# A change to a kernel

A Trainium2 kernel in Tile for eight cores. Each change is traced through the code before it is run; then its result is given, and at the end why.

## The inputs

From the reference program:

~~~python
D_MODEL = 1024
BATCH = 1
SEQ = 1024
DEPTH = 2
GRID_W = 64
CTX_LEN = 256
N_HEADS = 8
N_KV_HEADS = 2
HEAD_DIM = 64
GROUP = N_HEADS // N_KV_HEADS
ATTN_W = N_HEADS * HEAD_DIM
KV_W = N_KV_HEADS * HEAD_DIM
SHORT_W = 512
SHORT_K = 3
CONF_W = 512
CONF_K = 31
N_BRANCH = 3
Q_BLOCK = 128
ROPE_THETA = 10000.0
RMS_EPS = 1e-6
LN_EPS = 1e-5
SPLIT_SIZES = (ATTN_W, KV_W, KV_W, ATTN_W,
               SHORT_W, SHORT_W, SHORT_W, SHORT_W,
               CONF_W, CONF_W, CONF_W,
               N_BRANCH * D_MODEL)
D_IN = sum(SPLIT_SIZES)
K_LO = ATTN_W
V_HI = ATTN_W + 2 * KV_W
kernel_name = "hybrid_gqa_shortconv_conformer_dit_block"
_drawn_inputs = setup_float32
def setup_float32(seed: int = 0) -> dict:
    key = jax.random.key(0)
    ks = jax.random.split(key, 24)
    f32 = jnp.float32
    beta = (8.0 * DEPTH) ** -0.25
    def nrm(k, shape, scale):
        return jax.random.normal(k, shape, f32) * scale
    return {
        "x": nrm(ks[0], (BATCH, SEQ, D_MODEL), 1.0),
        "c": nrm(ks[1], (BATCH, D_MODEL), 1.0),
        "ctx": nrm(ks[2], (BATCH, CTX_LEN, D_MODEL), 1.0),
        "c_ctx": nrm(ks[3], (D_MODEL,), 1.0),
        "w_mod": nrm(ks[4], (DEPTH, D_MODEL, 3 * D_MODEL), D_MODEL ** -0.5),
        "b_mod": nrm(ks[5], (DEPTH, 3 * D_MODEL), 0.02),
        "w_in": nrm(ks[6], (DEPTH, D_MODEL, D_IN), D_MODEL ** -0.5),
        "q_gain": 1.0 + nrm(ks[7], (DEPTH, HEAD_DIM), 0.02),
        "k_gain": 1.0 + nrm(ks[8], (DEPTH, HEAD_DIM), 0.02),
        "w_proj_attn": nrm(ks[9], (DEPTH, ATTN_W, D_MODEL), beta * ATTN_W ** -0.5),
        "w_short_conv": nrm(ks[10], (DEPTH, SHORT_K, SHORT_W), SHORT_K ** -0.5),
        "w_proj_short": nrm(ks[11], (DEPTH, SHORT_W, D_MODEL), beta * SHORT_W ** -0.5),
        "w_conf_dw": nrm(ks[12], (DEPTH, CONF_K, CONF_W), CONF_K ** -0.5),
        "b_conf_dw": nrm(ks[13], (DEPTH, CONF_W), 0.02),
        "conf_ln_g": 1.0 + nrm(ks[14], (DEPTH, CONF_W), 0.02),
        "conf_ln_b": nrm(ks[15], (DEPTH, CONF_W), 0.02),
        "w_proj_conf": nrm(ks[16], (DEPTH, CONF_W, D_MODEL), beta * CONF_W ** -0.5),
        "b_proj_conf": nrm(ks[17], (DEPTH, D_MODEL), 0.02),
        "w_out": nrm(ks[18], (DEPTH, D_MODEL, D_MODEL), beta * D_MODEL ** -0.5),
        "post_ln_g": 1.0 + nrm(ks[19], (DEPTH, D_MODEL), 0.02),
        "post_ln_b": nrm(ks[20], (DEPTH, D_MODEL), 0.02),
    }
def setup_float32(seed=0):
    import zlib
    import numpy as np
    out = dict(_drawn_inputs(seed))
    spreads = {}
    factors = {'ctx': 8.0,
     'c_ctx': 6.027,
     'b_mod': 6.147,
     'q_gain': 8.0,
     'k_gain': 8.0,
     'b_conf_dw': 8.0,
     'conf_ln_g': 58.661,
     'conf_ln_b': 53.441,
     'b_proj_conf': 35.364}
    for name, (base, spread) in spreads.items():
        noise = np.random.default_rng([zlib.crc32(name.encode()), seed]).standard_normal(out[name].shape)
        drawn = base * np.exp(spread * noise) if base else spread * noise
        out[name] = __import__('jax').numpy.asarray(drawn.astype(out[name].dtype))
    for name, factor in factors.items():
        out[name] = (out[name] * factor).astype(out[name].dtype)
    return out
def setup_inputs():
    return {k: jnp.asarray(v).astype(jnp.bfloat16) for k, v in setup_float32(0).items()}
~~~

## The kernel

This version passes the check below. Parts that the changes do not touch are left out, as marked.

~~~python
import numpy as np
import ml_dtypes
import concourse.bass as bass
from concourse import mybir
BF = mybir.dt.bfloat16
F32 = mybir.dt.float32
I32 = mybir.dt.int32
AF = mybir.ActivationFunctionType
OP = mybir.AluOpType
AX = mybir.AxisListType
GROUPS = [list(range(8))]
ALPHA = (2.0 * 2) ** 0.25
O_Q, O_KV, O_ZA, O_SB, O_SC, O_SH, O_ZS, O_CA, O_CG, O_ZC, O_G = (
    0, 512, 768, 1280, 1792, 2304, 2816, 3328, 3840, 4352, 4864)
KA, KVV, KC, KVC, KL, KW = 0, 256, 386, 450, 482, 546
def input_shard_spec():
    r = ("core_a", "core_b", "hbm")
    return {
        "x": (None, r, None),
        "ctx": (None, r, None),
        "w_mod": (None, None, r),
        "b_mod": (None, r),
    }
C_ID, C_PERM, C_1, C_MK, C_BLK, C_M32, C_N = 0, 128, 256, 259, 263, 265, 297
def _consts():
    p = np.arange(128)
    c = np.zeros((128, C_N), np.float32)
    c[:, C_ID:C_ID + 128] = np.eye(128)
    c[p, C_PERM + (p ^ 16)] = 1.0
    for i in range(3):
        c[:, C_1 + i] = 1.0 / (512 << i)
    for i in range(4):
        c[i, C_MK + i] = -1.0
        c[64 + i, C_MK + i] = -1.0
    c[p, C_BLK + p // 64] = 0.5 / 64
    c[p, C_M32 + p % 32] = 1.0
    return c.astype(ml_dtypes.bfloat16)
def _rope():
    n = np.arange(1024)
    fr = 10000.0 ** (-np.arange(16) / 16.0)
    tab = np.zeros((8, 128, 256), np.float32)
    for f in range(128):
        d = f % 64
        pos = (n // 64) if d < 32 else (n % 64)
        ang = pos * fr[d % 16]
        sgn = -1.0 if (d % 32) < 16 else 1.0
        tab[:, f, 0:128] = np.cos(ang).reshape(8, 128)
        tab[:, f, 128:256] = (sgn * np.sin(ang)).reshape(8, 128)
    return tab
def kernel(tc, ins, outs):
    nc = tc.nc
    V, S, G, PE = nc.vector, nc.scalar, nc.gpsimd, nc.tensor
    out = outs[0]
    const_d = nc.inline_tensor(_consts(), name="kconst")
    rope_d = nc.inline_tensor(_rope(), name="krope")
    pid_s = nc.sync.partition_id()
    pid_v = nc.vector.partition_id()
    from contextlib import ExitStack
    st = ExitStack()
    with st:
        P1 = st.enter_context(tc.sbuf_pool(name="persist", bufs=1))
        W2 = st.enter_context(tc.sbuf_pool(name="work2", bufs=2))
        WP = st.enter_context(tc.sbuf_pool(name="weights", bufs=1))
        PP = st.enter_context(tc.psum_pool(name="pproj", bufs=3))
        PS = st.enter_context(tc.psum_pool(name="patt", bufs=3))
        PO = st.enter_context(tc.psum_pool(name="pacc", bufs=2))
        RING = 12 * 8192
        ring = [0, 0]
        def wtile(shape):
            n = 2 * int(np.prod(shape[1:]))
            off = ring[1] if ring[1] + n <= RING else 0
            ring[0] += 1
            ring[1] = off + n
            i = ring[0]
            return WP.tile(shape, BF, name=f"w{i}", tag=f"w{i}", offset=off)
        chain = []
        mods = []
        def wdma(out_, in_, depth=3):
            h = out_.shape[1] // 2
            for a in (0, h):
                d = nc.sync.dma_start(out=out_[:, a:a + h], in_=in_[:, a:a + h])
                if len(chain) == 6:
                    tc.add_manual_dep(d.ins, mods[0].ins.name, mybir.DependencyInfo(mybir.DependencyClass.Sync, mybir.DependencyReason.DATA), reason="modulation first")
                if len(chain) >= depth:
                    tc.add_manual_dep(d.ins, chain[-depth].ins.name, mybir.DependencyInfo(mybir.DependencyClass.Sync, mybir.DependencyReason.DATA), reason="queue depth")
                chain.append(d)
        def pproj(dt=F32, n=512):
            return PP.tile([128, n], dt, name="pp", tag="pp")
        c_rows = P1.tile([22, 128], BF, name="c_rows")
        nc.sync.dma_start(out=c_rows[0:8, :], in_=ins["c"][0].rearrange("(k p) -> k p", p=128))
        S.dma_start(out=c_rows[8:16, :], in_=ins["c_ctx"].rearrange("(k p) -> k p", p=128))
        S.dma_start(out=c_rows[16:22, :], in_=ins["b_mod"].rearrange("l (c p) -> (l c) p", p=128))
        cst = P1.tile([128, C_N], BF, name="cst")
        S.dma_start(out=cst[:], in_=const_d[:, :])
        wm0 = wtile([128, 8, 384])
        wdma(wm0[:, :, 0:384], ins["w_mod"][0].rearrange("(k p) n -> p k n", p=128))
        x_nat = P1.tile([128, 1024], BF, name="x_nat", tag="tA")
        ctx_nat = P1.tile([32, 1024], BF, name="ctx_nat", tag="tB")
        S.dma_start(out=x_nat[:], in_=ins["x"][0])
        S.dma_start(out=ctx_nat[:], in_=ins["ctx"][0])
        ident, perm = (cst[:, a:a + 128] for a in (C_ID, C_PERM))
        blk2 = cst[:, C_BLK:C_BLK + 2]
        prm = P1.tile([100, 128], BF, name="prm")
        row = 0
        R = {}
        for nm in ("q_gain", "k_gain"):
            R[nm] = row
            nc.sync.dma_start(out=prm[row:row + 2, :].rearrange("r (h d) -> r h d", h=2), in_=ins[nm][:, :].unsqueeze(1).to_broadcast([2, 2, 64]))
            row += 2
        rope = P1.tile([128, 256], F32, name="rope")
        dwr = []
        for l in range(2):
            t = P1.tile([128, 128], BF, name=f"dwr{l}")
            V.memset(t[:], 0.0)
            dwr.append(t)
        def load_params_a():
            nc.sync.dma_start(out=rope[:], in_=rope_d[bass.ds(pid_s, 1)].squeeze(0))
        def load_params_b():
            row = 4
            for nm, n in (("w_short_conv", 24), ("b_conf_dw", 8), ("conf_ln_g", 8), ("conf_ln_b", 8),
                          ("b_proj_conf", 16), ("post_ln_g", 16), ("post_ln_b", 16)):
                src = ins[nm]
                src = src.rearrange("l k (c p) -> (l k c) p", p=128) if nm == "w_short_conv" else \
                    src.rearrange("l (c p) -> (l c) p", p=128)
                nc.sync.dma_start(out=prm[row:row + n, :], in_=src)
                R[nm] = row
                row += n
        def load_dwr(l):
            w = ins["w_conf_dw"][l]
            for j in range(4):
                nm_ = 8 if j < 3 else 7
                nc.sync.dma_start(out=dwr[l][0:16 * nm_, 32 * j:32 * j + 32],
                                  in_=w[bass.ds(j, nm_, 4), :].rearrange("m (a i) -> m a i", i=32))
        def wchunk_cols(l, col, n):
            t = wtile([128, 8, n])
            wdma(t[:, :, 0:n], ins["w_in"][l].rearrange("(k p) n -> p k n", p=128)[:, :, col:col + n])
            return t
        pc = pproj(BF, 1024)
        PE.transpose(pc[:, 0:22], c_rows[:], ident[0:22, 0:22])
        cth = P1.tile([128, 16], F32, name="cth")
        S.activation(cth[:], pc[:, 0:16], AF.Tanh, scale=0.5)
        csi0 = P1.tile([128, 16], F32, name="csi0")
        V.scalar_tensor_tensor(csi0[:], cth[:], 1.0, pc[:, 0:16], OP.add, OP.mult)
        csi = P1.tile([128, 2, 16], BF, name="csi")
        V.tensor_scalar(csi[:, 0, :], csi0[:], 0.5, None, OP.mult)
        V.scalar_tensor_tensor(csi[:, 1, :], csi0[:], 0.5, csi[:, 0, :], OP.mult, OP.subtract)
        csk = P1.tile([128, 8, 4], BF, name="csk")
        V.tensor_copy(csk[:].rearrange("p k (s v) -> p s v k", s=2), csi[:].rearrange("p s (v k) -> p s v k", v=2))
        bmT = P1.tile([128, 6], F32, name="bmT")
        V.tensor_copy(bmT[:], pc[:, 16:22])
        modc = [P1.tile([128, 24, 2], F32, name=f"modc{l}") for l in range(2)]
        def mod_layer(l, wm):
            ps = pproj()
            for c in range(3):
                for k in range(8):
                    PE.matmul(ps[:, 4 * c:4 * c + 4], wm[:, k, 128 * c:128 * c + 128], csk[:, k, :], start=(k == 0), stop=(k == 7))
            pv = ps[:, 0:12].rearrange("p (c v) -> p c v", v=4)
            snd = P1.tile([128, 3, 2], F32, name=f"mod_tx{l}")
            V.tensor_tensor(snd[:], pv[:, :, 0:2], bmT[:, 3 * l:3 * l + 3].unsqueeze(2).to_broadcast([128, 3, 2]), OP.add)
            mods.append(V.tensor_tensor(snd[:], snd[:], pv[:, :, 2:4], OP.add))
            dst = modc[l][:].rearrange("p (r c) v -> p r (c v)", c=3)
            with tc.collective(replica_groups=GROUPS, shared_outs=[dst], sems=1, stream="mod") as cc:
                (rs,) = cc.sems
                inc = cc.remote_dma_broadcast_einops(dst, snd[:].rearrange("p c v -> p (c v)"), remote_sem=rs, repeat="R p c -> S p R c")
                cc.wait_inc(rs, inc, acquire=[dst])
        def mod_cols(l):
            V.tensor_scalar(modc[l][:, 8:16, :], modc[l][:, 8:16, :], 1.0, None, OP.add)
            V.tensor_scalar(modc[l][:, 16:24, :], modc[l][:, 16:24, :], 0.5, None, OP.mult)
        mod_layer(0, wm0)
        permf = P1.tile([128, 128], F32, name="permf")
        V.tensor_copy(permf[:], perm)
        qa = [P1.tile([128, 4, 160], BF, name=f"qa{g}") for g in range(2)]
        kvs = P1.tile([128, KW], BF, name="kvs")
        kvrx = P1.tile([128, 8, KW], BF, name="kvrx")
        vc = P1.tile([128, 2, 130], BF, name="vc")
        V.memset(kvs[:], 0.0)
        V.memset(kvs[64:68, 0:128], 1.0)
        V.memset(kvs[0:4, 128:256], 1.0)
        V.memset(kvs[64:68, KC:KC + 32], 1.0)
        V.memset(kvs[0:4, KC + 32:KC + 64], 1.0)
        for g in range(2):
            V.memset(qa[g][:], 0.0)
            V.memset(kvs[:, KVV + 65 * g + 64:KVV + 65 * g + 65], 2.0)
            V.memset(vc[:, :, 65 * g + 64:65 * g + 65], 2.0)
        hrx = P1.tile([128, 10, 256], BF, name="hrx")
        V.memset(hrx[:, 0, :], 0.0)
        V.memset(hrx[:, 9, :], 0.0)
        hs = P1.tile([128, 4, 64], BF, name="hs")
        V.memset(hs[:], 0.0)
        hp = P1.tile([128, 4, 224], BF, name="hp")
        V.memset(hp[:], 0.0)
        sp = P1.tile([128, 4, 164], BF, name="sp")
        xT = P1.tile([128, 8, 160], BF, name="xT", tag="xT")
        axT = P1.tile([128, 8, 160], BF, name="axT")
        for hf in range(2):
            px = pproj(BF, 1024)
            pxv = px[:, 0:640].rearrange("p (k n) -> p k n", n=160)
            for kk in range(4):
                k = 4 * hf + kk
                PE.transpose(pxv[:, kk, 0:128], x_nat[:, 128 * k:128 * k + 128], ident)
                PE.transpose(pxv[:, kk, 128:160], ctx_nat[:, 128 * k:128 * k + 128], ident[0:32, 0:32])
            V.tensor_copy(xT[:, 4 * hf:4 * hf + 4, :], pxv)
            S.activation(axT[:, 4 * hf:4 * hf + 4, :], pxv, AF.Copy, scale=ALPHA)
        prT = P1.tile([128, 100], F32, name="prT")
        shT = P1.tile([128, 24], BF, name="shT")
        hcb = P1.tile([128, 8], F32, name="hcb")
        hcg = P1.tile([128, 8], F32, name="hcg")
        def params_a():
            pd = pproj(BF, 1024)
            PE.transpose(pd[:, 0:4], prm[0:4, :], ident[0:4, 0:4])
            V.tensor_copy(prT[:, 0:4], pd[:, 0:4])
        def params_b():
            pd = pproj(BF, 1024)
            PE.transpose(pd[:, 0:100], prm[:], ident[0:100, 0:100])
            V.tensor_copy(prT[:, 4:100], pd[:, 4:100])
            a = R["w_short_conv"]
            V.tensor_scalar(shT[:], pd[:, a:a + 24], 0.5, None, OP.mult)
            V.tensor_scalar(hcb[:], prT[:, R["conf_ln_b"]:R["conf_ln_b"] + 8], 0.5, None, OP.mult)
            V.tensor_scalar(hcg[:], prT[:, R["conf_ln_g"]:R["conf_ln_g"] + 8], 0.5, None, OP.mult)
        def pcol(nm, l, i=0, n=None):
            nn = {"b_proj_conf": 8, "post_ln_g": 8, "post_ln_b": 8, "q_gain": 1, "k_gain": 1}.get(nm, 4)
            c0 = R[nm] + l * nn + i
            return prT[:, c0:c0 + (n or 1)]
        u = P1.tile([128, 8, 160], BF, name="u")
        ulo = P1.tile([128, 8, 32], BF, name="ulo")
        ah1 = P1.tile([128, 8, 128], BF, name="ah1")
        def rsqrt(h, n, dsts):
            y = W2.tile([128, n], F32, name="nw_y", tag=f"nwy{n}")
            t = W2.tile([128, n], F32, name="nw_t", tag=f"nwt{n}")
# ... lines 230 to 242 left out
        def ln_cols(zt, zq, nk, ones, cx):
# ... lines 244 to 250 left out
            mn = W2.tile([128, n], F32, name="lnm", tag=f"lnm{n}")
            V.tensor_copy(mn[:], pst[:, 0:n])
            x = W2.tile([128, n], F32, name="lnx", tag=f"lnx{n}")
            V.scalar_tensor_tensor(x[:], mn[:], 0.5, mn[:], OP.mult, OP.mult)
            V.scalar_tensor_tensor(x[:], pst[:, n:2 * n], 0.5e-5, x[:], OP.add, OP.subtract)
            yb = W2.tile([128, 2, n], BF, name="lnyb", tag=f"lnyb{n}")
# ... lines 257 to 263 left out
            ab = W2.tile([128, 2, 160], BF, name="lnab", tag="lnab")
            S.activation(ab[:, :, 0:nt], pb[:, 0:2 * nt].rearrange("p (i n) -> p i n", n=nt), AF.Copy)
            return ab
        def make_D(l):
            pd = pproj(BF, 1024)
            PE.transpose(pd[:, 0:128], dwr[l][:], ident)
            wd = P1.tile([128, 128], BF, name="wd", tag="wd")
            V.tensor_scalar(wd[:], pd[:, 0:128], 0.5, None, OP.mult)
            D = P1.tile([128, 128, 32], BF, name="D", tag="D")
            mk = cst[:, C_M32:C_M32 + 32].unsqueeze(1)
            for i in range(4):
                G.tensor_tensor(D[:, 32 * i:32 * i + 32, :], wd[:, 32 * i:32 * i + 32].unsqueeze(2).to_broadcast([128, 32, 32]),
                                mk.to_broadcast([128, 32, 32]), OP.mult)
            return D
        def make_sg(l):
            sg = P1.tile([128, 12, 128], BF, name="sg", tag="sg")
            src = shT[:, 12 * l:12 * l + 12]
            G.affine_select(out=sg[:], in_=src.unsqueeze(2).to_broadcast([128, 12, 128]),
                            pattern=[[0, 12], [-1, 128]], compare_op=OP.is_equal, fill=0.0, base=0, channel_multiplier=1)
            return sg
        params_a()
        mod_cols(0)
        uc32 = P1.tile([128, 8, 32], F32, name="uc32")
# ... lines 287 to 296 left out
        def layer(l):
# ... lines 298 to 307 left out
            def mm(ps, w, n):
                for k in range(8):
                    PE.matmul(ps, w(k), u[:, k, 0:n], start=(k == 0), stop=(k == 7))
            def proj(w, cols, n):
                ps = pproj()
                v = ps[:, 0:len(cols) * n].rearrange("p (c n) -> p c n", n=n)
                for i, c in enumerate(cols):
                    mm(v[:, i, :], (lambda k: w[:, k, 128 * c:128 * c + 128]), n)
                return v
            def norm_stat(pv, n, cx):
                nn = 160 if cx else 128
                sq = W2.tile([128, 4, 160], BF, name="sq", tag="sq", bufs=1)
                S.activation(sq[:, 0:n, 0:nn], pv, AF.Square)
                nc_ = 4 * n if cx else 2 * n
                pss = PO.tile([128, 512], F32, name="pss", tag="po")
# ... lines 323 to 326 left out
                x = W2.tile([128, 16], F32, name="ssx", tag="ssxc")
                V.tensor_scalar(x[:, 0:nc_], pss[:, 0:nc_], 0.5e-6, None, OP.add)
                y = W2.tile([128, 16], F32, name="ssy", tag="ssy")
                yhl = W2.tile([128, 2, 16], BF, name="yhl", tag="yhl")
                rsqrt(x[:, 0:nc_], nc_, [yhl[:, 0, 0:nc_], y[:, 0:nc_]])
                V.tensor_tensor(yhl[:, 1, 0:nc_], y[:, 0:nc_], yhl[:, 0, 0:nc_], OP.subtract)
                return yhl
            def norm_rope(pv, n, j0, ntot, yhl, cx, gain, sink):
                nn = 160 if cx else 128
                py = PO.tile([128, 512], F32, name="py", tag="po")
# ... lines 337 to 345 left out
                qn = W2.tile([128, n, nn], qdt, name="qn", tag="qn")
                V.scalar_tensor_tensor(qn[:], pv, gain, yv, OP.mult, OP.mult)
                return lambda: rope_stage(qn, n, ntot, sink)
            def rope_stage(qn, n, ntot, sink):
                pr = PO.tile([128, 512], F32, name="pr", tag="po")
                prv = pr[:, 0:n * 128].rearrange("p (c n) -> p c n", n=128)
                PE.matmul(prv, permf[:] if l == 0 else perm, qn[:, :, 0:128], start=True, stop=True)
                t1 = W2.tile([128, n, 128], F32, name="rt1", tag="rt", bufs=3)
                cosb = rope[:, 0:128].unsqueeze(1).to_broadcast([128, n, 128])
                sinb = rope[:, 128:256].unsqueeze(1).to_broadcast([128, n, 128])
                (V if ntot == 1 else G).tensor_tensor(t1[:], qn[:, :, 0:128], cosb, OP.mult)
                t2 = W2.tile([128, n, 128], F32, name="rt2", tag="rt", bufs=3)
                V.tensor_tensor(t2[:], prv, sinb, OP.mult)
                sink(t1, t2, qn)
# ... lines 360 to 374 left out
            def ksink(t1, t2, qn):
                V.tensor_tensor(kvs[0:64, 0:128], t1[0:64, 0, :], t2[0:64, 0, :], OP.add)
                V.tensor_tensor(kvs[64:128, 128:256], t1[64:128, 0, :], t2[64:128, 0, :], OP.add)
                for g in range(2):
                    b = slice(64 * g, 64 * g + 64)
                    V.tensor_copy(kvs[b, KC + 32 * g:KC + 32 * g + 32], qn[b, 0, 128:160])
                    if l == 0:
                        V.tensor_tensor(kvs[b, KL + 32 * g:KL + 32 * g + 32], qn[b, 0, 128:160], kvs[b, KC + 32 * g:KC + 32 * g + 32], OP.subtract)
            qraw = P1.tile([128, 4, 160], F32, name="qraw")
            def q_proj(h):
                ps = pproj()
                v = ps[:, 0:2 * nt].rearrange("p (c n) -> p c n", n=nt)
                for i in range(2):
                    j = 2 * h + i
                    for k in range(8):
                        for g in range(2):
                            PE.matmul(v[64 * g:64 * g + 64, i, :], w_q[:, k, 256 * g + 64 * j:256 * g + 64 * j + 64], u[:, k, 0:nt], start=(k == 0), stop=(k == 7))
                S.activation(qraw[:, 2 * h:2 * h + 2, 0:nt], v, AF.Copy)
            def qsink(j0):
                def f(t1, t2, qn):
                    jj = slice(j0, j0 + 2)
                    V.tensor_tensor(qa[0][0:64, jj, 0:128], t1[0:64], t2[0:64], OP.add)
                    G.tensor_tensor(qa[1][64:128, jj, 0:128], t1[64:128], t2[64:128], OP.add)
                    if l == 0:
                        V.tensor_copy(qa[0][0:64, jj, 128:160], qn[0:64, :, 128:160])
                        G.tensor_copy(qa[1][64:128, jj, 128:160], qn[64:128, :, 128:160])
                return f
            kraw = P1.tile([128, 1, 160], F32, name="kraw")
            S.activation(kraw[:], kv_, AF.Copy)
# ... lines 404 to 406 left out
            kr()
            with tc.collective(replica_groups=GROUPS, shared_outs=[kvrx[:, :, 0:kw]], sems=1, stream="kv") as cc:
                (rs,) = cc.sems
                inc = cc.remote_dma_broadcast_einops(kvrx[:, :, 0:kw], kvs[:, 0:kw], remote_sem=rs, repeat="R p c -> S p R c")
                cc.wait_inc(rs, inc, acquire=[kvrx[:, :, 0:kw]])
            if last:
                zn, agb = pend.pop()
# ... lines 414 to 421 left out
            def conf_g(h):
                pg = proj(w_cg, [2 * h, 2 * h + 1], nt)
                tg = W2.tile([128, 2, 160], BF, name="tg", tag="ev", bufs=6)
                S.activation(tg[:, :, 0:nt], pg, AF.Tanh, scale=0.5)
                tgs[h] = tg
            def conf_a(h):
                tg = tgs[h]
                pa = proj(w_ca, [2 * h, 2 * h + 1], nt)
                V.scalar_tensor_tensor(hp[:, 2 * h:2 * h + 2, 15:143], tg[:, :, 0:128], 1.0, pa[:, :, 0:128], OP.add, OP.mult)
                if l == 0:
                    V.scalar_tensor_tensor(hp[:, 2 * h:2 * h + 2, 173:205], tg[:, :, 128:160], 1.0, pa[:, :, 128:160], OP.add, OP.mult)
# ... lines 433 to 440 left out
            W = {}
            def short_a(h):
                if h == 0:
                    W["sc"] = wchunk_cols(l, O_SC, 512)
                pg = proj(W["sc"], [2 * h, 2 * h + 1], nt)
                tg = W2.tile([128, 2, 160], BF, name="tg2", tag="tg2")
                S.activation(tg[:, :, 0:nt], pg, AF.Copy)
                W["tg", h] = tg
            def short_b(h):
                if h == 0:
                    W["sh"] = wchunk_cols(l, O_SH, 512)
                pa = proj(W["sh"], [2 * h, 2 * h + 1], nt)
                tg = W["tg", h]
                V.tensor_tensor(sp[:, 2 * h:2 * h + 2, 1:129], tg[:, :, 0:128], pa[:, :, 0:128], OP.mult)
                if l == 0:
                    V.tensor_tensor(sp[:, 2 * h:2 * h + 2, 131:163], tg[:, :, 128:160], pa[:, :, 128:160], OP.mult)
            hdst = hrx[:, 1:9, :]
            def halo_send():
# ... lines 459 to 462 left out
                if l == 0:
# ... lines 464 to 466 left out
                    G.tensor_copy(hs[:, :, 63:64], sp[:, :, 131:132])
                with tc.collective(replica_groups=GROUPS, shared_outs=[hdst], sems=1, stream="halo") as cc:
                    (rs,) = cc.sems
                    inc = cc.remote_dma_broadcast_einops(hdst, hs[:].rearrange("p c e -> p (c e)"), remote_sem=rs, repeat="R p c -> S p R c")
                    cc.wait_inc(rs, inc, acquire=[hdst])
                if l == 0:
                    params_b()
# ... lines 474 to 479 left out
            gt = P1.tile([128, 24, 160], BF, name="gt", tag="gt")
            def gate_unit(q, h):
                if h == 0:
                    W["g", q] = wchunk_cols(l, O_G + 512 * q, 512)
                pg = proj(W["g", q], [2 * h, 2 * h + 1], nt)
                S.activation(gt[:, 4 * q + 2 * h:4 * q + 2 * h + 2, 0:nt], pg, AF.Tanh, scale=0.5)
            def silu_unit(col, name, h):
                if h == 0:
                    W[name] = wchunk_cols(l, col, 512)
                    W[name + "t"] = P1.tile([128, 4, 160], BF, name=name, tag=name)
                t = W[name + "t"]
                pz = proj(W[name], [2 * h, 2 * h + 1], nt)
                th = W2.tile([128, 2, 160], BF, name="th", tag="ev", bufs=6)
                S.activation(th[:, :, 0:nt], pz, AF.Tanh, scale=0.5)
                V.scalar_tensor_tensor(t[:, 2 * h:2 * h + 2, 0:nt], th[:, :, 0:nt], 1.0, pz, OP.add, OP.mult)
            nv = 190 if l == 0 else 128
            hw = nv + 28
            H = [P1.tile([128, 4, 218], BF, name=f"H{q}") for q in range(4)]
            hc2 = P1.tile([128, 4, 160], BF, name="hc2")
            hq = P1.tile([128, 4, 160], BF, name="hq")
# ... lines 500 to 515 left out
            def conv_unit(c):
                Dv = W["D"][:].rearrange("p (m c q) i -> p m c q i", m=8, q=4)
                pcv = pproj()
                for m_ in range(8):
                    for q in range(4):
                        PE.matmul(pcv[32 * q:32 * q + 32, 0:nv], Dv[:, m_, c, q, :], H[q][:, c, 4 * m_:4 * m_ + nv], start=(m_ == 0), stop=(m_ == 7), tile_position=(0, 32 * q))
                b_ = pcol("b_conf_dw", l, c)
                V.tensor_scalar(hc2[:, c, 0:128], pcv[:, 0:128], b_, None, OP.add)
                if l == 0:
                    V.tensor_scalar(hc2[:, c, 128:160], pcv[:, 158:190], b_, None, OP.add)
                V.tensor_tensor(hq[:, c, 0:nt], hc2[:, c, 0:nt], hc2[:, c, 0:nt], OP.mult)
            def conf_ln():
# ... lines 528 to 531 left out
                s1 = P1.tile([128, 4, 160], BF, name="s1", tag="s1")
                for c in range(4):
                    th = W2.tile([128, 160], BF, name="thc", tag="thc")
                    S.activation(th[:, 0:nt], hn[:, c, 0:nt], AF.Tanh, scale=hcg[:, 4 * l + c:4 * l + c + 1], bias=hcb[:, 4 * l + c:4 * l + c + 1])
                    yy = W2.tile([128, 160], BF, name="yyc", tag="yyc")
# ... lines 537 to 539 left out
            yb = P1.tile([128, 4, 160], BF, name="yb")
            yc = P1.tile([128, 4, 160], BF, name="yc")
            ya = P1.tile([128, 4, 160], BF, name="ya")
            def yc_unit():
                V.scalar_tensor_tensor(yc[:, :, 0:nt], W["s1"][:, :, 0:nt], 0.25, W["szct"][:, :, 0:nt], OP.mult, OP.mult)
            def sb_unit(h):
                if h == 0:
                    W["sb"] = wchunk_cols(l, O_SB, 512)
                pb = proj(W["sb"], [2 * h, 2 * h + 1], nt)
                ss = W["szst"]
                V.tensor_tensor(ss[:, 2 * h:2 * h + 2, 0:nt], pb, ss[:, 2 * h:2 * h + 2, 0:nt], OP.mult)
            nv2 = 162 if l == 0 else 128
            def short_conv(h):
                ss = W["szst"]
                pcv = pproj()
                pv = pcv[:, 0:2 * nv2].rearrange("p (c n) -> p c n", n=nv2)
                for i in range(2):
                    c = 2 * h + i
                    for k in range(3):
                        PE.matmul(pv[:, i, :], W["sg"][:, 4 * k + c, :], sp[:, c, k:k + nv2], start=(k == 0), stop=(k == 2))
                V.tensor_tensor(yb[:, 2 * h:2 * h + 2, 0:128], pv[:, :, 0:128], ss[:, 2 * h:2 * h + 2, 0:128], OP.mult)
                if l == 0:
                    V.tensor_tensor(yb[:, 2 * h:2 * h + 2, 128:160], pv[:, :, 130:162], ss[:, 2 * h:2 * h + 2, 128:160], OP.mult)
            wos = []
            def load_wo():
                for h in range(2):
                    wo = wtile([128, 8, 512])
                    wdma(wo[:], ins["w_out"][l].rearrange("(k p) n -> p k n", p=128)[:, :, 512 * h:512 * h + 512])
                    wos.append(wo)
            def gate_wo():
                gr = P1.tile([128, 2, 512], BF, name="gr", tag="tA")
                gbf = P1.tile([128, 8], BF, name="gbf")
                V.tensor_copy(gbf[:].unsqueeze(2), modc[1][:, 16:24, 0:1])
                for h in range(2):
                    pg = pproj()
                    for i in range(4):
                        PE.matmul(pg[:, 128 * i:128 * i + 128], gbf[:, 4 * h + i:4 * h + i + 1].to_broadcast([128, 128]), ident, start=True, stop=True)
                    S.activation(gr[:, h, :], pg[:], AF.Copy)
                W["gr"] = gr
            def gate_wo_piece(i):
                h, k = i // 4, 2 * (i % 4)
                w_ = wos[h][:, k:k + 2, :]
                V.tensor_tensor(w_, w_, W["gr"][:, h, :].unsqueeze(1).to_broadcast([128, 2, 512]), OP.mult)
            def U(f, *a):
                return lambda: f(*a)
            def seq(*fs):
                def run():
                    for f in fs:
                        f()
                return run
            fill = [U(short_a, 0), U(short_b, 0), U(short_a, 1), seq(U(short_b, 1), halo_send)]
            fill += [U(gate_unit, q, h) for q in range(6) for h in range(2)][:9]
# ... lines 592 to 601 left out
            def fl(n=1):
                for _ in range(n):
                    if fill:
                        fill.pop(0)()
            vcc = W2.tile([128, 8, 32], BF, name="vcc", tag="vcc", bufs=1)
# ... lines 607 to 612 left out
            mx = W2.tile([128, 8, 3], F32, name="mx", tag="mx")
            for j in range(4):
                for q in range(2):
                    for g in range(2):
                        lo = 64 * g
                        ps = PS.tile([128, 512], F32, name="ps", tag="ps")
# ... lines 619 to 622 left out
            for jp in range(2):
                for g in range(2):
                    lo = 64 * g
                    ps = PS.tile([128, 512], F32, name="ps", tag="ps")
                    for i in range(2):
                        PE.matmul(ps[:, 256 * i:256 * i + 256].rearrange("p (a b) -> p a b", b=32), qa[g][lo:lo + 64, 2 * jp + i, 0:128],
                                  kvrx[lo:lo + 64, :, KC + 32 * g:KC + 32 * g + 32], start=True, stop=True)
                    V.tensor_reduce(mx[:, 4 * g + 2 * jp:4 * g + 2 * jp + 2, 2:3].squeeze(2), ps[:].rearrange("p (i b) -> p i b", i=2), AX.X, OP.max)
                fl()
            m = W2.tile([128, 8], BF, name="m", tag="m")
            V.tensor_reduce(m[:], mx[:], AX.X, OP.max)
            if l == 0:
                mc = W2.tile([32, 8], BF, name="mc", tag="mc")
                for jp in range(2):
                    for g in range(2):
                        lo = 64 * g
                        ps = PS.tile([128, 512], F32, name="ps", tag="ps")
                        for i in range(2):
                            PE.matmul(ps[0:32, 256 * i:256 * i + 256].rearrange("p (a b) -> p a b", b=32), qa[g][lo:lo + 64, 2 * jp + i, 128:160],
                                      kvrx[lo:lo + 64, :, KC + 32 * g:KC + 32 * g + 32], start=True, stop=True)
                        V.tensor_reduce(mc[:, 4 * g + 2 * jp:4 * g + 2 * jp + 2], ps[0:32, :].rearrange("p (i b) -> p i b", i=2), AX.X, OP.max)
                    fl()
            for g in range(2):
                a0 = 64 - 64 * g
                pm = pproj()
                PE.matmul(pm[a0:a0 + 4, 0:128], m[:, 4 * g:4 * g + 4], ident, start=True, stop=True)
                mk = cst[a0:a0 + 4, C_MK:C_MK + 4].unsqueeze(2)
                V.tensor_tensor(qa[g][a0:a0 + 4, :, 0:128], pm[a0:a0 + 4, 0:128].unsqueeze(1).to_broadcast([4, 4, 128]),
                                mk.to_broadcast([4, 4, 128]), OP.mult)
                if l == 0:
                    pm = pproj()
                    PE.matmul(pm[a0:a0 + 4, 0:32], mc[:, 4 * g:4 * g + 4], ident[0:32, 0:32], start=True, stop=True)
                    V.tensor_tensor(qa[g][a0:a0 + 4, :, 128:160], pm[a0:a0 + 4, 0:32].unsqueeze(1).to_broadcast([4, 4, 32]),
                                    mk.to_broadcast([4, 4, 32]), OP.mult)
            fl(len(fill))
            fill += fill2
            pog = [PO.tile([128, 512], F32, name="po", tag="po") for g in range(2)]
            steps = [(r, g) for r in range(10) for g in range(2)]
            pts = {}
            def score(r, g):
                ps = PS.tile([128, 512], F32, name="ps", tag="ps")
                if r < 8:
                    PE.matmul(ps[:].rearrange("p (a b) -> p a b", b=128), kvrx[:, r, 128 * g:128 * g + 128], qa[g][:, :, 0:128], start=True, stop=True)
                else:
                    for i in range(4):
                        PE.matmul(ps[32 * i:32 * i + 32, :].rearrange("p (a b) -> p a b", b=128), kvrx[:, 4 * (r - 8) + i, KC + 32 * g:KC + 32 * g + 32], qa[g][:, :, 0:128], start=True, stop=(l == 1), tile_position=(0, 32 * i))
                    if l == 0:
                        for i in range(4):
                            PE.matmul(ps[32 * i:32 * i + 32, :].rearrange("p (a b) -> p a b", b=128), kvrx[:, 4 * (r - 8) + i, KL + 32 * g:KL + 32 * g + 32], qa[g][:, :, 0:128], start=False, stop=True, tile_position=(0, 32 * i))
                pt = W2.tile([128, 512], BF, name="pt", tag="pt", bufs=4)
                S.activation(pt[:], ps[:], AF.Exp, scale=0.125)
                pts[r, g] = pt
            def pvmm(r, g):
                pt = pts.pop((r, g))
                rhs = kvrx[:, r, KVV + 65 * g:KVV + 65 * g + 65] if r < 8 else vc[:, r - 8, 65 * g:65 * g + 65]
                for j in range(4):
                    PE.matmul(pog[g][:, 65 * j:65 * j + 65], pt[:, 128 * j:128 * j + 128], rhs, start=(r == 0 and j == 0), stop=(r == 9), skip_group_check=True)
            for i, s_ in enumerate(steps):
                score(*s_)
                if i >= 2:
                    pvmm(*steps[i - 2])
                    fl()
            if l == 0:
                ptc = []
                for t in range(2):
                    ps = PS.tile([128, 512], F32, name="ps", tag="ps")
                    for g in range(2):
                        for hl in range(2):
                            for i in range(4):
                                c0 = (KC, KL)[hl] + 32 * g
                                PE.matmul(ps[32 * i:32 * i + 32, 128 * g:128 * g + 128].rearrange("p (a b) -> p a b", b=32), kvrx[:, 4 * t + i, c0:c0 + 32], qa[g][:, :, 128:160], start=(hl == 0), stop=(hl == 1), tile_position=(0, 32 * i))
                    pt = W2.tile([128, 512], BF, name="pt", tag="pt", bufs=4)
                    S.activation(pt[:, 0:256], ps[:, 0:256], AF.Exp, scale=0.125)
                    ptc.append(pt)
            pvmm(*steps[-2])
            pvmm(*steps[-1])
            oN = P1.tile([128, 8, 64], BF, name="oN")
            for g in range(2):
                pv = pog[g][:, 0:260].rearrange("p (j d) -> p j d", d=65)
                rec = W2.tile([128, 4], F32, name="rec", tag="rec")
                V.reciprocal(rec[:].unsqueeze(2), pv[:, :, 64:65])
                V.tensor_tensor(oN[:, 4 * g:4 * g + 4, :], pv[:, :, 0:64], rec[:].unsqueeze(2).to_broadcast([128, 4, 64]), OP.mult)
            pT = PO.tile([128, 1024], BF, name="pT", tag="po")
            pTv = pT[:, 0:640].rearrange("p (k n) -> p k n", n=160)
            for j in range(4):
                PE.transpose(pTv[:, j, 0:128], oN[:, 2 * j:2 * j + 2, :].rearrange("p a b -> p (a b)"), ident)
            if l == 0:
                oNc = P1.tile([32, 8, 64], BF, name="oNc")
                for g in range(2):
                    poc = PO.tile([128, 512], F32, name="po", tag="po")
                    for t in range(2):
                        for j in range(4):
                            PE.matmul(poc[0:32, 65 * j:65 * j + 65], ptc[t][:, 128 * g + 32 * j:128 * g + 32 * j + 32], vc[:, t, 65 * g:65 * g + 65], start=(t == 0 and j == 0), stop=(t == 1), skip_group_check=True)
                    pv = poc[0:32, 0:260].rearrange("p (j d) -> p j d", d=65)
                    rec = W2.tile([128, 4], F32, name="rec", tag="rec")
                    V.reciprocal(rec[0:32].unsqueeze(2), pv[:, :, 64:65])
                    V.tensor_tensor(oNc[:, 4 * g:4 * g + 4, :], pv[:, :, 0:64], rec[0:32].unsqueeze(2).to_broadcast([32, 4, 64]), OP.mult)
                pT2 = PO.tile([128, 1024], BF, name="pT2", tag="po")
                for j in range(4):
                    PE.transpose(pT2[:, 32 * j:32 * j + 32], oNc[:, 2 * j:2 * j + 2, :].rearrange("p a b -> p (a b)"), ident[0:32, 0:32])
            fl(len(fill))
            sa = W["szat"]
            V.tensor_tensor(ya[:, :, 0:128], pTv[:, :, 0:128], sa[:, :, 0:128], OP.mult)
            if l == 0:
                V.tensor_tensor(ya[:, :, 128:160], pT2[:, 0:128].rearrange("p (k n) -> p k n", n=32), sa[:, :, 128:160], OP.mult)
            fill += fill3
            fl(len(fill))
            wps = wtile([128, 4, 1024])
            wdma(wps[:], ins["w_proj_short"][l].rearrange("(k p) n -> p k n", p=128))
            wpc = wtile([128, 4, 1024])
            wdma(wpc[:], ins["w_proj_conf"][l].rearrange("(k p) n -> p k n", p=128))
            wpa = wtile([128, 4, 1024])
            wdma(wpa[:], ins["w_proj_attn"][l].rearrange("(k p) n -> p k n", p=128))
            if not last:
                load_wo()
            mg = P1.tile([128, 8, 160], BF, name="mg")
            def br(b, w, yv, d0):
                pb = pproj()
                v = pb[:, 0:2 * nt].rearrange("p (c n) -> p c n", n=nt)
                for i in range(2):
                    for k in range(4):
                        PE.matmul(v[:, i, :], w[:, k, 128 * (d0 + i):128 * (d0 + i) + 128], yv[:, k, 0:nt], start=(k == 0), stop=(k == 3))
                mt = W2.tile([128, 2, 160], BF, name="mt", tag="ev", bufs=6)
                g_ = gt[:, 8 * b + d0:8 * b + d0 + 2, 0:nt]
                if b == 2:
                    cb = W2.tile([128, 2, 160], BF, name="cb", tag="ev", bufs=6)
                    for i in range(2):
                        S.activation(cb[:, i, 0:nt], v[:, i, :], AF.Identity, bias=pcol("b_proj_conf", l, d0 + i))
                    V.scalar_tensor_tensor(mt[:, :, 0:nt], g_, 1.0, cb[:, :, 0:nt], OP.add, OP.mult)
                else:
                    V.scalar_tensor_tensor(mt[:, :, 0:nt], g_, 1.0, v, OP.add, OP.mult)
                return mt
            for d0 in range(0, 8, 2):
                m1 = br(1, wps, yb, d0)
                m2 = br(2, wpc, yc, d0)
                V.tensor_tensor(mg[:, d0:d0 + 2, 0:nt], m1[:, :, 0:nt], m2[:, :, 0:nt], OP.add)
            for d0 in range(0, 8, 2):
                m0 = br(0, wpa, ya, d0)
                V.tensor_tensor(mg[:, d0:d0 + 2, 0:nt], mg[:, d0:d0 + 2, 0:nt], m0[:, :, 0:nt], OP.add)
            if not last:
                mod_cols(1)
                AB = P1.tile([128, 4, 8], F32, name="AB")
                for v_ in range(2):
                    V.tensor_tensor(AB[:, 2 * v_, :], modc[1][:, 8:16, v_], pcol("post_ln_g", 0, 0, 8), OP.mult)
                    V.tensor_tensor(AB[:, 2 * v_ + 1, :], modc[1][:, 8:16, v_], pcol("post_ln_b", 0, 0, 8), OP.mult)
                    V.tensor_tensor(AB[:, 2 * v_ + 1, :], AB[:, 2 * v_ + 1, :], modc[1][:, 0:8, v_], OP.add)
                agb = P1.tile([128, 2, 8], F32, name="agb")
                V.tensor_scalar(agb[:, 0, :], pcol("post_ln_g", 0, 0, 8), ALPHA, None, OP.mult)
                V.tensor_scalar(agb[:, 1, :], pcol("post_ln_b", 0, 0, 8), ALPHA, None, OP.mult)
                z = P1.tile([128, 8, 160], BF, name="z")
                zq = P1.tile([128, 8, 160], BF, name="zq", tag="xT")
                for d0 in range(0, 8, 2):
                    po = pproj()
                    v = po[:, 0:2 * nt].rearrange("p (c n) -> p c n", n=nt)
                    for i in range(2):
                        d = d0 + i
                        for k in range(8):
                            PE.matmul(v[:, i, :], wos[d // 4][:, k, 128 * (d % 4):128 * (d % 4) + 128], mg[:, k, 0:nt], start=(k == 0), stop=(k == 7))
                    for i in range(2):
                        d = d0 + i
                        V.scalar_tensor_tensor(z[:, d, 0:128], v[:, i, 0:128], modc[0][:, 16 + d, 0:1], axT[:, d, 0:128], OP.mult, OP.add)
                        V.scalar_tensor_tensor(z[:, d, 128:160], v[:, i, 128:160], modc[0][:, 16 + d, 1:2], axT[:, d, 128:160], OP.mult, OP.add)
                    S.activation(zq[:, d0:d0 + 2, :], z[:, d0:d0 + 2, :], AF.Square)
                ab = ln_cols(z, zq, 8, (cst[:, C_1 + 1:C_1 + 2], cst[:, C_1 + 2:C_1 + 3]), True)
                zn = z
                for k in range(0, 8, 4):
                    V.tensor_tensor(zn[:, k:k + 4, :], z[:, k:k + 4, :], ab[:, 0:1, :].to_broadcast([128, 4, nt]), OP.mult)
                    V.tensor_tensor(zn[:, k:k + 4, :], zn[:, k:k + 4, :], ab[:, 1:2, :].to_broadcast([128, 4, nt]), OP.subtract)
                    for d in range(k, k + 4):
                        if d % 4 < 3:
                            S.activation(u[:, d, 0:128], zn[:, d, 0:128], AF.Identity, scale=AB[:, 0, d:d + 1], bias=AB[:, 1, d:d + 1])
                        else:
                            V.tensor_scalar(u[:, d, 0:128], zn[:, d, 0:128], AB[:, 0, d:d + 1], AB[:, 1, d:d + 1], OP.mult, OP.add)
                    V.tensor_tensor(u[:, k:k + 4, 128:160], zn[:, k:k + 4, 128:160], AB[:, 2, k:k + 4].unsqueeze(2).to_broadcast([128, 4, 32]), OP.mult)
                    V.tensor_tensor(u[:, k:k + 4, 128:160], u[:, k:k + 4, 128:160], AB[:, 3, k:k + 4].unsqueeze(2).to_broadcast([128, 4, 32]), OP.add)
                pend.append((zn, agb))
            else:
                gb = P1.tile([128, 2, 1024], BF, name="gb", tag="D")
                S.dma_start(out=gb[:, 0, :], in_=ins["post_ln_g"][1:2, :].to_broadcast([128, 1024]))
                S.dma_start(out=gb[:, 1, :], in_=ins["post_ln_b"][1:2, :].to_broadcast([128, 1024]))
                bst = P1.tile([128, 2, 6], F32, name="bst")
                pos = []
                for h in range(2):
                    po = PO.tile([128, 512], F32, name="po", tag="po")
                    for i in range(4):
                        PE.matmul(po[:, 128 * i:128 * i + 128], ah1[:, 4 * h + i, :], ident, start=(i == 0), stop=False, skip_group_check=True)
                    for k in range(8):
                        PE.matmul(po[:], mg[:, k, 0:128], wos[h][:, k, :], start=False, stop=(k == 7), skip_group_check=True)
                    V.bn_stats(bst[:, h, :], po[:])
                    pos.append(po)
                fo = P1.tile([128, 2, 512], BF, name="fo", tag="tB")
                fr = WP.tile([128, 2, 8, 512], BF, name="fr", tag="fr", offset=0)
                ftb = P1.tile([128, 2, 512], F32, name="ftb", tag="gt")
                with tc.manual_schedule(engines={mybir.EngineType.DVE}):
                    mv = P1.tile([128, 2], F32, name="mv")
                    V.bn_aggr(mv[:], bst[:].rearrange("p a b -> p (a b)"))
                    x = P1.tile([128, 1], F32, name="fx")
                    V.tensor_scalar(x[:], mv[:, 1:2], 0.5, 0.5e-5, OP.mult, OP.add)
                    V.scalar_tensor_tensor(ftb[:, 0, :], pos[0][:], mv[:, 0:1], gb[:, 0, 0:512], OP.subtract, OP.mult)
                    y = P1.tile([128, 1], F32, name="fy")
                    rsqrt(x[:], 1, [y[:]])
                    V.scalar_tensor_tensor(fo[:, 0, :], ftb[:, 0, :], y[:], gb[:, 1, 0:512], OP.mult, OP.add)
                    V.scalar_tensor_tensor(ftb[:, 1, :], pos[1][:], mv[:, 0:1], gb[:, 0, 512:1024], OP.subtract, OP.mult)
                    V.scalar_tensor_tensor(fo[:, 1, :], ftb[:, 1, :], y[:], gb[:, 1, 512:1024], OP.mult, OP.add)
                for h in range(2):
                    with tc.collective(replica_groups=GROUPS, shared_outs=[fr[:, h, :, :]], sems=1, stream=f"fin{h}") as cc:
                        (rs,) = cc.sems
                        inc = cc.remote_dma_broadcast_einops(fr[:, h, :, :], fo[:, h, :], remote_sem=rs, repeat="R p c -> S p R c")
                        cc.wait_inc(rs, inc, acquire=[fr[:, h, :, :]])
                for h in range(2):
                    (nc.sync if h == 0 else S).dma_start(out=out[0].rearrange("(r p) f -> p r f", p=128)[:, :, 512 * h:512 * h + 512], in_=fr[:, h, :, :])
        layer(0)
        layer(1)
~~~

## The check

Each version is built for the chip and then run in the instruction-level simulator with its race detector on. The run must end, and the outputs must be finite and agree with the reference within bounds. A version can fail by a data race, a semaphore race, a deadlock, NaN or inf, wrong values, a read of memory that it has not written, or a refusal by the build. The simulator fills memory that was never written with NaN and refuses most reads of bytes that still belong to an earlier tile. Tile gives a tile its slot at its first write; tiles of one tag take their slots in the order in which the code first writes them, while other ready work may be reordered; a deadlock over slots is found when the kernel is built.

## Change 1, to the kernel above

~~~diff
--- before.py
+++ after.py
@@ -2,6 +2,8 @@
 import ml_dtypes
 import concourse.bass as bass
 from concourse import mybir
+from concourse.replica_groups import get_dma_mask_from_physical, logical_to_physical_core_id
+from concourse.libnrt import PhysicalAddress
 BF = mybir.dt.bfloat16
 F32 = mybir.dt.float32
 I32 = mybir.dt.int32
@@ -824,11 +826,19 @@
                     V.scalar_tensor_tensor(fo[:, 0, :], ftb[:, 0, :], y[:], gb[:, 1, 0:512], OP.mult, OP.add)
                     V.scalar_tensor_tensor(ftb[:, 1, :], pos[1][:], mv[:, 0:1], gb[:, 0, 512:1024], OP.subtract, OP.mult)
                     V.scalar_tensor_tensor(fo[:, 1, :], ftb[:, 1, :], y[:], gb[:, 1, 512:1024], OP.mult, OP.add)
-                for h in range(2):
-                    with tc.collective(replica_groups=GROUPS, shared_outs=[fr[:, h, :, :]], sems=1, stream=f"fin{h}") as cc:
-                        (rs,) = cc.sems
-                        inc = cc.remote_dma_broadcast_einops(fr[:, h, :, :], fo[:, h, :], remote_sem=rs, repeat="R p c -> S p R c")
-                        cc.wait_inc(rs, inc, acquire=[fr[:, h, :, :]])
+                with tc.collective(replica_groups=GROUPS, shared_outs=[fr[:]], sems=2, stream="fin") as cc:
+                    for arm in tc.SwitchCoreId([mybir.EngineType.Pool]):
+                        me = arm.logical % 8
+                        def phys(r):
+                            return logical_to_physical_core_id(arm.logical - me + r, arm.node_id_4, trn_type="TRN2")
+                        to = PhysicalAddress.from_phys(phys(0))
+                        for h in range(2):
+                            cc.remote_dma(fr[:, h, me, :], fo[:, h, :], remote_sem=cc.sems[h], pid=to.pnc, routing_id=to.rid,
+                                          dma_engine_mask=get_dma_mask_from_physical(phys(me), phys(0)))
+                        if me == 0:
+                            n = sum(get_dma_mask_from_physical(phys(r), phys(0)).bit_count() for r in range(8))
+                            for h in range(2):
+                                cc.wait_inc(cc.sems[h], n, acquire=[fr[:, h, :, :]])
                 for h in range(2):
                     (nc.sync if h == 0 else S).dma_start(out=out[0].rearrange("(r p) f -> p r f", p=128)[:, :, 512 * h:512 * h + 512], in_=fr[:, h, :, :])
         layer(0)
~~~

### Trace

1. The hunks in order. First hunk: imports `get_dma_mask_from_physical`, `logical_to_physical_core_id` and `PhysicalAddress`; no memory touched. Second hunk: two broadcast collectives on streams `fin0` and `fin1`, with one semaphore each, become one collective on stream `fin` with `sems=2` and `shared_outs=[fr[:]]`. Inside it a switch over core ids on the Pool engine makes one arm per core. Each arm sends `fo[:, h, :]` to `fr[:, h, me, :]` on the core named by `to`, twice, and the arm with `me == 0` alone waits. No pool, tag or PSUM bank changes. The two output DMAs below stay as they were.

2. Shapes and legality. `fo` is `[128, 2, 512]` BF, so `fo[:, h, :]` is 128 partitions by 512 elements, 1024 bytes each. `fr` is `[128, 2, 8, 512]`, so `fr[:, h, me, :]` is also 128 by 512, with `me` a Python integer in 0..7. For me=0, h=0 the byte range in a partition is 0..1023; for me=3, h=1 it is 8192+3072=11264..12287; for me=7, h=1 it is 15360..16383. The last byte is the last of the tile's 16384. The dtype is the same on both sides, so no cast arises. Both operands are in SBUF, which DMA may touch. Nothing is out of range here.

3. Destination core. Is it the peer or always one core? `to = PhysicalAddress.from_phys(phys(0))`, and `phys(r)` maps `arm.logical - me + r`. For logical 0, `phys(0)` is core 0; for logical 3, 3-3+0=0; for logical 7, 7-7+0=0. Every arm therefore sends to core 0 of the group. The removed call had `repeat="R p c -> S p R c"` over `GROUPS`, which filled slot R on each receiver S. The new code is a gather: core 0 receives eight slots for each h, and cores 1 to 7 receive none.

4. The count on core 0. The wait is for `n`, the sum over r = 0..7 of the bits in the mask between core r and core 0. Each send uses exactly the mask with its own `phys(me)` in place of `phys(r)`. If each engine in the mask adds one, the eight sends for h=0 add n to `cc.sems[0]`, and those for h=1 add n to `cc.sems[1]`. The Trainium skill's DMA page says that each participating engine posts a strongly ordered +1 after its data, and that only the full count means all data landed. How the remote call itself counts is not printed, so the match is plausible but not closed by a line. The two halves have separate semaphores, so one half cannot fill the other's count. On core 0 the order from arrival to output is then carried by `acquire=[fr[:, h, :, :]]`.

5. The senders' side. Is `fo` complete before it is sent? `fo[:, 0, :]` and `fo[:, 1, :]` are written by the two `V.scalar_tensor_tensor(fo...` lines, and the send names `fo[:, h, :]` as its source, so the data dependence is visible to the scheduler. With both halves in one collective, half 0 may leave later than it did; that costs time only.

6. The removed waits. Each core formerly ran `cc.wait_inc(rs, inc, acquire=[fr[:, h, :, :]])` for h=0 and h=1. Now these stand under `if me == 0:`. On core 3 the arm issues two sends and ends: no wait, and, by step 3, no arrival. The absence of a wait cannot hang core 3, as nothing there waits for semaphores that stay at zero.

7. Who reads `fr` on core 3? The loop after the collective is outside the switch and has no test of `me`: `(nc.sync if h == 0 else S).dma_start(out=out[0].rearrange(...)..., in_=fr[:, h, :, :])`. It runs on all eight cores. It reads all 8 slots of each half, 16384 bytes a partition. On core 3 the writers of those bytes under the name `fr` must be listed: the remote sends name `fr[:, h, me, :]`, but the bytes go to core 0; no memset, copy or load names `fr`. Even core 3's own slot, `fr[:, h, 3, :]`, is written only on core 0. So all sixteen slots on core 3 have no writer. The same trace holds for cores 1 and 7.

8. What do those bytes hold? `fr` comes from `WP` with `offset=0`, where the weight ring lives. The first ring tile `wm0` has 8*384*2=6144 bytes at offset 0. The ring wraps at 98304 with `off = ring[1] if ring[1] + n <= RING else 0`, and chunks of 8192 bytes follow, so bytes 0..16383 were weight storage. On cores 1 to 7 they therefore hold earlier weight tiles rather than results. A read of bytes that still belong to an earlier tile is in most cases refused. If it were let through, seven cores would store weights as output, which would be wrong values instead.

9. Could `shared_outs=[fr[:]]` count as a write on every core? It declares the tile to the collective and can give it its slot and order the output DMA after it, but it moves no bytes. The seven cores' memory remains as it was. Whether the declaration alone satisfies the simulator's ownership tracking is not shown by a printed line.

10. Core 0's reuse of the same bytes. Can core 7's write land while core 0 still reads a weight at offset 0? The declared `shared_outs` is the collective's handle for readiness, as it was for the broadcasts. `wos` and the branch weights are read before `po` and hence before core 0's own `fo`, but core 7 is ordered against that only through the collective's handshake. No line contradicts it. The left-out parts of `halo_send`, `ln_cols` and `rsqrt` are not involved.

11. Weighing. The certain fault is on cores 1 to 7: the output DMAs read a `fr` that nobody wrote there, over bytes of old weight tiles. It is met on every schedule. Wrong values on those cores are the form it takes if the read is not refused; a mismatch in `n` would be a hang, and the builder's treatment of a wait in only one arm is unknown, both less supported. The forecast is a refused read of another tile's data at the final output DMA. The version passes only if nothing but core 0 is held to these rules.

Verdict before the run: it reads memory that it has not written, or goes out of bounds (chance of passing: 20 in 100).

### Result

The version read memory that it had not written, or went out of bounds.

~~~text
concourse.bass_interp.WorkerFailure: Worker process crashed during simulation: 2 (exit code 1)
Worker 2 raised RuntimeError: Attempt to read data for sbuf tensor fr_3663 (id: 322) accessed memory that's potentially conflicting with
- w38_2901 (line 77, id: 252)
~~~

## Trying a fix

Step 7 found this: worker 2 is a core whose `fr_3663` (id 322) gets no bytes, so its output DMA meets `w38_2901` (line 77, the ring's `WP.tile`, id 252). The store needs the receiver's restriction to `me == 0`; a switch after the collective supplies it.

~~~diff
--- before.py
+++ after.py
@@ -840,6 +840,8 @@
                             for h in range(2):
                                 cc.wait_inc(cc.sems[h], n, acquire=[fr[:, h, :, :]])
-                for h in range(2):
-                    (nc.sync if h == 0 else S).dma_start(out=out[0].rearrange("(r p) f -> p r f", p=128)[:, :, 512 * h:512 * h + 512], in_=fr[:, h, :, :])
+                for arm in tc.SwitchCoreId([mybir.EngineType.Pool]):
+                    if arm.logical % 8 == 0:
+                        for h in range(2):
+                            G.dma_start(out=out[0].rearrange("(r p) f -> p r f", p=128)[:, :, 512 * h:512 * h + 512], in_=fr[:, h, :, :])
         layer(0)
         layer(1)
~~~

Only core 0, which receives all eight slots of each half, still reads `fr`, and the read waits for the declared counts. Pool issues both stores, so the switch covers their engine. The main risk is that the check compares `out` on the other seven cores, where it is now unwritten. Further risks are `n` differing from what the sends add, and a refusal of DMAs or empty arms in the second switch. Chance of passing: 62 in 100.

The patched version passed the check.

The run shows that for the check it is enough that `fr` is read and `out` written on core 0; it does not separate the restriction from the move of both stores to Pool, and the patched version was not run on a chip. The patch cures the fault, since no core that receives nothing reads `fr`. It gives up the stores of cores 1 to 7 and the use of two issuing engines.

## Why change 1 failed

The deciding rule is the checker's, as the section on the check states it: most reads of bytes that still belong to an earlier tile are refused. A `wait_inc` in one arm does not exempt the other cores: the join pads their count, so there too the output DMA went ahead. Before the change the broadcast protected that DMA, filling all eight slots of both halves on every core. By the code a chip running the failing version would store old weight bytes on seven cores; not run on a chip.

The trace in hindsight. Step 7 decided it, with step 3 fixing the destination; step 8 named the kind of owner correctly, a ring weight.

Step 6 is false in "nothing there waits for semaphores that stay at zero": in the failing version the output DMA after the join waits for the largest count over the arms, n, and the join pads the other arms up to it. Its conclusion of no hang stands. Steps 8 and 11 say that wrong values would follow if the read were let through; the runs do not settle this. The patched version stores nothing on those seven cores and passes, so the check does not need their stores, but what it would make of weights stored there is not printed. Step 11 is false in "a mismatch in `n` would be a hang": only an `n` above what the sends add would hang, while an `n` below it would let the output DMA start before all data had landed.

The failed run settles step 9: `shared_outs=[fr[:]]` gave core 1 no ownership. The patched version keeps the same sends and counts, so in the simulator step 4's doubt over `n` did not become a failure. It also adds no local write of `fr`, and no race was reported, so step 10's order on core 0 held in the simulator with the collective as the change wrote it. Step 8's "chunks of 8192 bytes follow" rests partly on weight loads in left-out lines.

To carry over. When a broadcast to all cores becomes a gather to one, list every later reader of the receive buffer that still runs on all cores, and check who writes those bytes on a core that receives nothing.
